# A change to a kernel

A Trainium2 kernel in Tile for eight cores. Each change is traced through the code before it is run; then its result is given, and at the end why.

## The inputs

From the reference program:

~~~python
D_MODEL = 1024
BATCH = 1
SEQ = 256
DEPTH = 1
MIX_WIDTH = D_MODEL
HEAD_DIM = 64
ATTN_WIDTH = MIX_WIDTH // 2
N_ATTN_HEADS = ATTN_WIDTH // HEAD_DIM
CONV_WIDTH = MIX_WIDTH - ATTN_WIDTH
CONV_GROUPS = 8
CONV_KERNEL = 31
MOBA_BLOCK = 256
MOBA_TOPK = 3
Q_CHUNK = 32
N_BUCKETS = 32
MAX_DISTANCE = 1024
FFN_HIDDEN = 2816
FFN_CONV = 3
EPS = 1e-6
NEG = -1e30
kernel_name = "hymba_moba_conformer_convffn_adaln"
_drawn_inputs = setup_float32
def setup_float32(seed: int = 0) -> dict:
    key = jax.random.key(0)
    ks = jax.random.split(key, 20)
    D, F = D_MODEL, FFN_HIDDEN
    n_in = 3 * ATTN_WIDTH + 2 * CONV_WIDTH
    nrm = jax.random.normal
    f32 = jnp.float32
    return {
        "x": nrm(ks[0], (BATCH, SEQ, D), f32),
        "c": nrm(ks[1], (BATCH, D), f32),
        "rel_bias": 0.5 * nrm(ks[2], (N_ATTN_HEADS, N_BUCKETS), f32),
        "ada_w": 0.5 * D ** -0.5 * nrm(ks[3], (DEPTH, D, 6 * D), f32),
        "ada_b": 0.02 * nrm(ks[4], (DEPTH, 6 * D), f32),
        "norm1_g": 1.0 + 0.05 * nrm(ks[5], (DEPTH, D), f32),
        "w_in": D ** -0.5 * nrm(ks[6], (DEPTH, D, n_in), f32),
        "q_norm_g": 1.0 + 0.05 * nrm(ks[7], (DEPTH, HEAD_DIM), f32),
        "k_norm_g": 1.0 + 0.05 * nrm(ks[8], (DEPTH, HEAD_DIM), f32),
        "conv_dw_w": CONV_KERNEL ** -0.5 * nrm(ks[9], (DEPTH, CONV_KERNEL, CONV_WIDTH), f32),
        "conv_dw_b": 0.02 * nrm(ks[10], (DEPTH, CONV_WIDTH), f32),
        "conv_norm_g": 1.0 + 0.05 * nrm(ks[11], (DEPTH, CONV_WIDTH), f32),
        "conv_norm_b": 0.02 * nrm(ks[12], (DEPTH, CONV_WIDTH), f32),
        "w_out": MIX_WIDTH ** -0.5 * nrm(ks[13], (DEPTH, MIX_WIDTH, D), f32),
        "norm2_g": 1.0 + 0.05 * nrm(ks[14], (DEPTH, D), f32),
        "w_up": D ** -0.5 * nrm(ks[15], (DEPTH, D, 2 * F), f32),
        "ffn_dw_w": FFN_CONV ** -0.5 * nrm(ks[16], (DEPTH, FFN_CONV, 2 * F), f32),
        "ffn_dw_b": 0.02 * nrm(ks[17], (DEPTH, 2 * F), f32),
        "w_down": F ** -0.5 * nrm(ks[18], (DEPTH, F, D), f32),
    }
def setup_float32(seed=0):
    import zlib
    import numpy as np
    out = dict(_drawn_inputs(seed))
    spreads = {}
    factors = {'rel_bias': 2.933,
     'ada_b': 2.775,
     'norm1_g': 6.585,
     'q_norm_g': 8.0,
     'k_norm_g': 8.0,
     'conv_dw_b': 8.0,
     'conv_norm_g': 7.189,
     'conv_norm_b': 29.733,
     'norm2_g': 3.757,
     'ffn_dw_b': 8.0}
    for name, (base, spread) in spreads.items():
        noise = np.random.default_rng([zlib.crc32(name.encode()), seed]).standard_normal(out[name].shape)
        drawn = base * np.exp(spread * noise) if base else spread * noise
        out[name] = __import__('jax').numpy.asarray(drawn.astype(out[name].dtype))
    for name, factor in factors.items():
        out[name] = (out[name] * factor).astype(out[name].dtype)
    return out
def setup_inputs():
    return {k: jnp.asarray(v).astype(jnp.bfloat16) for k, v in setup_float32(0).items()}
~~~

## The kernel

This version passes the check below. Parts that the changes do not touch are left out, as marked.

~~~python
import numpy as np
import concourse.bass as bass
from concourse import mybir
AF = mybir.ActivationFunctionType
ALU = mybir.AluOpType
AX = mybir.AxisListType
BF = mybir.dt.bfloat16
FH = mybir.dt.float16
F32 = mybir.dt.float32
ALL8 = ("core_a", "core_b", "hbm")
BUCKET_STARTS = [0, 1, 2, 3, 4, 5, 6, 7, 8, 9, 10, 11, 12, 13, 14, 15, 16, 21, 27, 35, 46, 59, 77, 99, 128, 166, 216]
EPS = 1e-6
def input_shard_spec():
    return {
# ... lines 15 to 22 left out
        "w_down": (None, ALL8, None),
# ... lines 24 to 35 left out
def kernel(tc, ins, outs):
    nc = tc.nc
    out = outs[0]
    V, S, G, T, SP = nc.vector, nc.scalar, nc.gpsimd, nc.tensor, nc.sync
    pid = SP.partition_id()
    oh_dram = nc.inline_tensor(_onehot(), name="t5_onehot")
    rank_dram = nc.inline_tensor(np.repeat(np.eye(8, dtype=np.float32)[:, None, :], 128, axis=1), name="rank_onehot")
    eye_dram = nc.inline_tensor(_eye(), name="eye128")
    ET = mybir.EngineType
    with tc.sbuf_pool(name="sb", bufs=1) as sb, tc.psum_pool(name="ps", bufs=1) as pp, tc.tile_pool(name="dr", bufs=1, space=bass.MemoryType.DRAM) as dr:
        with tc.manual_schedule(engines={ET.PE, ET.Activation, ET.DVE, ET.Pool, ET.SP}):
            body(tc, ins, out, V, S, G, T, SP, pid, sb, pp, dr, oh_dram, rank_dram, eye_dram)
def body(tc, ins, out, V, S, G, T, SP, pid, sb, pp, dr, oh_dram, rank_dram, eye_dram):
    def st(shape, dt, name):
        return sb.tile(shape, dt, name=name)
    def mm(name):
        return pp.tile([128, 512], F32, name=name, tag="mm", bufs=6)
    def sm(name):
        return pp.tile([128, 512], F32, name=name, tag="sm", bufs=2)
    def after(inst, *earlier):
        for e in earlier:
            tc.add_manual_dep(inst.ins, e.ins.name, mybir.DependencyInfo(mybir.DependencyClass.Sync, mybir.DependencyReason.DATA), reason="order")
        return inst
    c_t = st([128, 1], BF, "c_t")
    ada = st([128, 6144], BF, "ada")
    x_t = st([128, 2, 1024], BF, "x_t")
    eyeb = st([128, 128], BF, "eyeb")
    win = st([128, 8, 5, 64], BF, "win")
    stg1 = st([56, 128], BF, "stg1")
    stgA = st([16, 128], BF, "stgA")
    stgB = st([128, 128], BF, "stgB")
    stg3 = st([4, 704], BF, "stg3")
    oh = st([33, 384], BF, "oh")
    relc = st([33, 1], BF, "relc")
    rk = st([128, 8], F32, "rk")
    xo = st([128, 2, 128], BF, "xo")
    wout = st([128, 8, 128], BF, "wout")
    wupf = st([128, 5664], BF, "wup")
    wup = wupf[:, 0:5632].rearrange("p (k j n) -> p k j n", k=8, j=2)
    wdn = st([128, 3, 1024], BF, "wdn")
    m1s = st([128, 16], F32, "m1s")
    m1r = st([128, 8, 16], F32, "m1r")
    m2s = st([128, 32], F32, "m2s")
    m2r = st([128, 8, 32], F32, "m2r")
    ys = st([128, 256], BF, "ys")
    yr = st([128, 8, 256], BF, "yr")
    zs = st([128, 256], BF, "zs")
    zr = st([128, 8, 256], BF, "zr")
    qs = st([128, 2], F32, "qs")
    qr = st([128, 8, 2], F32, "qr")
    CH = ((0, 128), (128, 64), (192, 64))
    ZC = ((0, 96), (96, 96), (192, 64))
    PT = ((0, 192), (192, 64))
    hs = [st([128, 8, n], BF, f"hs{i}") for i, (_, n) in enumerate(CH)]
    hr = [st([128, 8, n], BF, f"hr{i}") for i, (_, n) in enumerate(CH)]
    fs = [st([n, 128], BF, f"fs{i}") for i, (_, n) in enumerate(CH)]
    fr = [st([n, 8, 128], BF, f"fr{i}") for i, (_, n) in enumerate(CH)]
    onef = st([128, 256], FH, "onef")
    V.memset(onef[:], 1.0)
    V.memset(relc[32:33, :], -1e30)
    V.memset(stgA[0:1, 0:64], 0.0)
    V.memset(stgB[:], 0.0)
    SP.dma_start(out=ada[:, 0:1024], in_=ins["ada_w"][0, :, 0:1024])
    S.dma_start(out=c_t[:], in_=ins["c"][0].rearrange("(p o) -> p o", o=1))
    S.preload_act_table_set("natural_log_exp_and_others")
    SP.dma_start(out=ada[:, 1024:2048], in_=ins["ada_w"][0, :, 1024:2048])
    S.dma_start(out=x_t[:, 0, :], in_=ins["x"][0, 0:128, :])
    SP.dma_start(out=x_t[:, 1, :], in_=ins["x"][0, 128:256, :])
    wi = ins["w_in"][0].rearrange("(k p) (j n) -> p k j n", p=128, j=5)[:, :, :, bass.ds(pid * 64, 64)]
    S.dma_start(out=eyeb[:], in_=eye_dram[:])
    S.dma_start(out=stg1[0:48, :], in_=ins["ada_b"][0].rearrange("(r f) -> r f", f=128))
    SP.dma_start(out=win[:, :, 2, :], in_=wi[:, :, 1, :])
    G.dma_start(out=stg1[48:56, :], in_=ins["norm1_g"][0].rearrange("(r f) -> r f", f=128))
    G.dma_start(out=oh[:], in_=oh_dram[:])
    G.dma_start(out=relc[0:32, :], in_=ins["rel_bias"][0].rearrange("(p o) -> p o", o=1))
    G.dma_start(out=stgA[0:1, 64:128], in_=ins["conv_dw_w"][0, 0:1, :])
    G.dma_start(out=stgA[1:16, :].rearrange("s (two c) -> s two c", two=2), in_=ins["conv_dw_w"][0, 1:31, :].rearrange("(s two) c -> s two c", two=2))
    fpar = st([128, 6, 4], F32, "fpar")
    mhalf = st([128, 2], F32, "mhalf")
    G.memset(fpar[:], 0.0)
# ... lines 116 to 122 stand in the diff
    yn = st([128, 2, 128], BF, "yn")
    cw = st([128, 16, 128], FH, "cw")
    bd = st([128, 128], BF, "bd")
# ... lines 126 to 139 stand in the diff
    V.memset(yn[:, :, 64:128], 0.0)
    V.memset(cw[:, :, 0:64], 0.0)
    V.memset(ok1[:], 1.0 / 1024)
    V.memset(ainp[:, 0:32], 0.0)
# ... lines 144 to 155 stand in the diff
        replica_groups=[list(range(8))],
        shared_outs=[m1r[:], m2r[:], yr[:], zr[:], qr[:], *[t[:] for t in hr], *[t[:] for t in fr]],
        sems=14,
    ) as cc:
        sems = cc.sems
        def send(dst, src, i):
            n = cc.remote_dma_broadcast_einops(dst, src, remote_sem=sems[i], repeat="R p f -> S p R f")
            cc.wait_inc(sems[i], n, acquire=[dst])
        ce = st([128, 1], F32, "ce")
        cs = st([128, 1], FH, "cs")
        S.activation(ce[:], c_t[:], AF.Exp, scale=-1.0)
        V.tensor_scalar(out=ce[:], in0=ce[:], scalar1=1.0, scalar2=None, op0=ALU.add)
        V.reciprocal(ce[:], ce[:])
        V.tensor_tensor(out=cs[:], in0=c_t[:], in1=ce[:], op=ALU.mult)
        warm(14)
        psm = sm("psm")
        for i in range(16):
            T.matmul(psm[:, i:i + 1], lhsT=ada[:, i * 128:(i + 1) * 128], rhs=cs[:], start=True, stop=True)
        warm(6)
# ... lines 175 to 184 stand in the diff
        G.dma_start(out=stgB[4:5, 64:128], in_=ins["conv_norm_b"][:])
        ps4 = sm("ps4")
        T.matmul(ps4[:, 0:384], lhsT=relc[:, 0:1].broadcast_to([33, 128]), rhs=oh[:], start=True, stop=True)
        par = st([128, 56], F32, "par")
        hpA = st([128, 16], BF, "hpA")
        cenf = st([128, 128], FH, "cenf")
        cen = cenf[:, 64:128]
        G.memset(cenf[:, 0:64], 0.0)
        ps1 = sm("ps1")
        T.matmul(ps1[:, 64:80], lhsT=stgA[:], rhs=eyeb[0:16, 0:16], start=True, stop=True)
        T.matmul(ps1[:, 0:56], lhsT=stg1[:], rhs=eyeb[0:56, 0:56], start=True, stop=True)
        warm(10)
        sq = st([128, 2, 512], BF, "sq")
        sv = st([128, 2, 512], BF, "sv")
        ss = st([128, 2, 2], F32, "ss")
        rx = st([128, 2], F32, "rx")
        dgx = st([128, 2, 128], FH, "dgx")
        for a in range(2):
            S.activation(sq[:, a, :], x_t[:, a, 0:512], AF.Square, accum_out=ss[:, 0, a:a + 1])
            V.scalar_tensor_tensor(out=sv[:, a, :], in0=x_t[:, a, 512:1024], scalar=1.0, in1=x_t[:, a, 512:1024], op0=ALU.mult, op1=ALU.mult, accum_out=ss[:, 1, a:a + 1])
        tb = st([128, 384], BF, "tb")
        S.activation(tb[:], ps4[:, 0:384], AF.Copy)
        tdr = dr.tile([128 * 384], BF, name="tdr")
        SP.dma_start(out=tdr[:].rearrange("(p f) -> p f", f=384), in_=tb[:])
        V.tensor_tensor(out=rx[:], in0=ss[:, 0, :], in1=ss[:, 1, :], op=ALU.add)
        V.tensor_copy(par[:], ps1[:, 0:56])
        S.activation(rx[:], rx[:], AF.Ln, scale=1.0 / 1024, bias=epst[:])
        S.activation(rx[:], rx[:], AF.Exp, scale=-0.5)
# ... lines 213 to 236 stand in the diff
        SP.dma_start(out=stgB[5:13, :], in_=ins["norm2_g"][0].rearrange("(r f) -> r f", f=128))
        wo = ins["w_out"][0]
        SP.dma_start(out=wout[0:64, :, :], in_=wo[0:512, :].rearrange("(r p) n -> p r n", p=64))
        SP.dma_start(out=stg3[0:3, :].rearrange("k (j n) -> k j n", j=2), in_=ins["ffn_dw_w"][0].rearrange("k (j n) -> k j n", j=2)[:, :, bass.ds(pid * 352, 352)])
        SP.dma_start(out=stg3[3:4, :].rearrange("k (j n) -> k j n", j=2), in_=ins["ffn_dw_b"][:].rearrange("k (j n) -> k j n", j=2)[:, :, bass.ds(pid * 352, 352)])
        biasT = st([128, 256], BF, "biasT")
        SP.dma_start(out=biasT[:], in_=tdr[127:127 + 128 * 383].rearrange("(p f) -> p f", f=383)[:, 0:256])
        SP.dma_start(out=ada[:, 4096:6144], in_=ins["ada_w"][0, :, 4096:6144])
        SP.dma_start(out=wout[64:128, :, :], in_=wo[512:1024, :].rearrange("(r p) n -> p r n", p=64))
        SP.dma_start(out=rk[:], in_=rank_dram[bass.ds(pid, 1), :, :].rearrange("o p f -> p (o f)"))
        SP.dma_start(out=xo[:], in_=ins["x"][0].rearrange("(a p) d -> p a d", p=128)[:, :, bass.ds(pid * 128, 128)])
        wu = ins["w_up"][0].rearrange("(k p) (j n) -> p k j n", p=128, j=2)[:, :, :, bass.ds(pid * 352, 352)]
        SP.dma_start(out=wup[:, :, 1, :], in_=wu[:, :, 1, :])
        SP.dma_start(out=wup[:, :, 0, :], in_=wu[:, :, 0, :])
# ... lines 251 to 317 stand in the diff
        T.matmul(psT[:, 256:384], lhsT=oneb[:], rhs=dn[:, 1, :], start=False, stop=True)
        pT = st([128, 384], BF, "pT")
        crs = st([128, 256], F32, "crs")
        S.activation(csq[64:128, :], psC[64:128, 0:256], AF.Square, bias=cbb[64:128, :])
        S.activation(pT[:], psT[:, 0:384], AF.Exp)
        pv = sm("pv")
        T.matmul(pv[:, 0:256], lhsT=o64[:], rhs=csq[:], start=True, stop=True)
# ... lines 325 to 350 stand in the diff
        send(yr[64:128, :, :], ys[64:128, :], 2)
        MI = (128, 128, 96)
        psf = sm("psf")
        for j in range(2):
            for i in range(3):
                m = MI[i]
                T.matmul(psf[0:m, (j * 3 + i) * 4:(j * 3 + i + 1) * 4], lhsT=stg3[:, j * 352 + i * 128:j * 352 + i * 128 + m], rhs=eyeb[0:4, 0:4], start=True, stop=True)
        for i in range(3):
            S.activation(fpar[0:MI[i], i:6:3, :], psf[0:MI[i], 0:24].rearrange("p (j c) -> p j c", c=4)[:, i:6:3, :], AF.Copy)
# ... lines 360 to 373 stand in the diff
        gs = st([128, 1], F32, "gs")
        V.tensor_tensor(out=gsel[:], in0=mod[:, 16:48].rearrange("p (a b) -> p a b", a=4), in1=rk[:].rearrange("p (o b) -> p o b", o=1).broadcast_to([128, 4, 8]), op=ALU.mult)
        V.tensor_reduce(out=gown[:], in_=gsel[:], op=ALU.add, axis=AX.X)
        V.tensor_tensor(out=gs[:], in0=gown[:, 0:1], in1=gown[:, 2:3], op=ALU.mult)
        xoT = st([128, 256], F32, "xoT")
# ... lines 379 to 384 stand in the diff
        nB = st([128, 6], F32, "nB")
        V.memset(nB[:], 0.0)
        def shift(j):
            for i in range(3):
# ... lines 389 to 397 stand in the diff
            for r in range(8):
                T.matmul(psO[c][:, 0:n], lhsT=wout[:, r, :], rhs=yr[:, r, lo:lo + n], start=(r == 0), stop=(r == 7))
            V.scalar_tensor_tensor(out=zs[:, lo:lo + n], in0=psO[c][:, 0:n], scalar=gs[:], in1=xs[:, lo:lo + n], op0=ALU.mult, op1=ALU.add)
            send(zr[:, :, lo:lo + n], zs[:, lo:lo + n], (4, 10, 13)[c])
        for c, (lo, n) in enumerate(ZC):
            V.scalar_tensor_tensor(out=x2f[:, lo:lo + n], in0=psO[c][:, 0:n], scalar=gown[:, 0:1], in1=xoT[:, lo:lo + n], op0=ALU.mult, op1=ALU.add)
        x2h = st([128, 256], FH, "x2h")
        sq2 = st([128, 256], BF, "sq2")
# ... lines 406 to 434 stand in the diff
        psU, pd = {}, {}
        G3, U3 = [(1, i) for i in range(3)], [(0, i) for i in range(3)]
        order = [U3[0], G3[0], U3[1], G3[1], U3[2], G3[2]]
        ut = [[st([128, PT[a][1]], F32, f"ut{a}{i}") for i in range(6)] for a in range(2)]
        def up(a, j, i, lo=None, n=None):
            if (a, j, i) not in psU:
                psU[a, j, i] = mm(f"pu{a}{j}{i}")
            if lo is None:
                lo, n = PT[a]
            o = lo - PT[a][0]
            for k in range(8):
                w0 = k * 704 + j * 352 + i * 128
                T.matmul(psU[a, j, i][:, o:o + n], lhsT=wupf[:, w0:w0 + 128], rhs=zr[:, k, lo:lo + n], start=(k == 0), stop=(k == 7))
        def scale(a, j, i):
            m, jj = MI[i], j * 3 + i
            lo, n = PT[a]
            V.tensor_tensor(out=hb[0:m, jj, 2 + lo:2 + lo + n], in0=psU[a, j, i][0:m, 0:n], in1=rbc[0:m, lo:lo + n], op=ALU.mult)
        def conv3(a, j, i):
            m, jj = MI[i], j * 3 + i
            lo, n = PT[a]
            pc = (mm, sm)[j](f"pc{a}{jj}")
            for k in range(3):
                T.matmul(pc[:, 0:n], lhsT=fdg[0:m, jj, k, :], rhs=hb[0:m, jj, k + lo:k + lo + n], start=(k == 0), stop=(k == 2))
            if j == 1:
                S.activation(sg[a][i][0:m, :], pc[0:m, 0:n], AF.Silu, bias=bp[0:m, jj:jj + 1])
            else:
                V.scalar_tensor_tensor(out=hid[a][i][0:m, :], in0=pc[0:m, 0:n], scalar=bp[0:m, jj:jj + 1], in1=sg[a][i][0:m, :], op0=ALU.add, op1=ALU.mult)
        def tapu(a, i):
            m = MI[i]
            lo, n = PT[a]
            t = ut[a][i][0:m, :]
            if (a, i) in DVE_TAPS:
                S.activation(t, hb[0:m, i, 2 + lo:2 + lo + n], AF.Identity, scale=fpar[0:m, i, 2:3], bias=bp[0:m, i:i + 1])
                for k in (1, 0):
                    V.scalar_tensor_tensor(out=t, in0=hb[0:m, i, k + lo:k + lo + n], scalar=fpar[0:m, i, k:k + 1], in1=t, op0=ALU.mult, op1=ALU.add)
            elif (a, i) in POOL_TAPS:
                w = ut[a][i + 3][0:m, :]
                S.activation(t, hb[0:m, i, 2 + lo:2 + lo + n], AF.Identity, scale=fpar[0:m, i, 2:3], bias=bp[0:m, i:i + 1])
                for k in (1, 0):
                    G.tensor_scalar(out=w, in0=hb[0:m, i, k + lo:k + lo + n], scalar1=fpar[0:m, i, k:k + 1], scalar2=None, op0=ALU.mult)
                    G.tensor_tensor(out=t, in0=t, in1=w, op=ALU.add)
        def gate(a, i):
            m = MI[i]
            V.tensor_tensor(out=hid[a][i][0:m, :], in0=ut[a][i][0:m, :], in1=sg[a][i][0:m, :], op=ALU.mult)
        DORD = ((1,2,0),(1,2,0),(0,1,2))
        def down(c, q):
            i = DORD[c][q]
            m = MI[i]
            lo, n = CH[c]
            a = c // 2
            lo -= PT[a][0]
            for hf in range(2):
                if (c, hf) not in pd:
                    pd[c, hf] = (mm, mm, sm)[c](f"pd{c}{hf}")
                for s in range(4):
                    d = hf * 512 + s * 128
                    T.matmul(pd[c, hf][:, s * n:(s + 1) * n], lhsT=wdn[0:m, i, d:d + 128], rhs=hid[a][i][0:m, lo:lo + n], start=(q == 0 and s == 0), stop=(q == 2 and s == 3))
        def ship(c):
            n = CH[c][1]
            for hf in range(2):
                dst = hs[c][:, hf * 4:(hf + 1) * 4, :].rearrange("p s f -> p (s f)")
                if hf == (0, 0, 1)[c]:
                    S.activation(dst, pd[c, hf][:, 0:4 * n], AF.Copy)
                else:
# ... lines 499 to 506 stand in the diff
            up(0, j, i)
        pq = sm("pq")
        T.matmul(pq[:, 0:256], lhsT=onef[:, 0:128], rhs=dr2[:].rearrange("p a b -> p (a b)"), start=True, stop=True)
        S.activation(rbc[:], pq[:, 0:256], AF.Copy)
        for j, i in order[4:]:
            up(0, j, i)
        g, u = G3, U3
        def tail_u(a, i):
            if (a, i) in DVE_TAPS + POOL_TAPS:
                gate(a, i)
            else:
                conv3(a, 0, i)
        DVE_TAPS = ((0,2),)
        POOL_TAPS = ((0,0),)
        plan = (
            (scale, 0, *u[0]), (tapu, 0, 0), (scale, 0, *g[0]), (scale, 0, *g[1]), (scale, 0, *u[1]), (scale, 0, *g[2]), (scale, 0, *u[2]),
            (conv3, 0, *g[0]), (conv3, 0, *g[1]), (tail_u, 0, 1), (up, 1, *u[0]), (scale, 1, *u[0]), (up, 1, *g[0]), (scale, 1, *g[0]), (tapu, 0, 2),
            (conv3, 0, *g[2]), (up, 1, *u[1]), (up, 1, *g[1]), (scale, 1, *u[1]), (tail_u, 0, 2), (scale, 1, *g[1]), (up, 1, *u[2]), (up, 1, *g[2]),
            (tail_u, 0, 0), (scale, 1, *u[2]), (scale, 1, *g[2]),
            (down, 0, 0), (down, 0, 1), (conv3, 1, *g[0]), (tail_u, 1, 0), (down, 0, 2), (ship, 0), (conv3, 1, *g[1]), (tail_u, 1, 1),
            (down, 1, 0), (conv3, 1, *g[2]), (tail_u, 1, 2), (down, 1, 1), (down, 1, 2), (ship, 1),
            (down, 2, 0), (down, 2, 1), (down, 2, 2), (ship, 2),
        )
        for f, *args in plan:
            f(*args)
        for c, (lo, n) in enumerate(CH):
            pf = mm(f"pf{c}")
            T.matmul(pf[0:n, 0:128], lhsT=x2h[:, lo:lo + n], rhs=eyeb[:], start=True, stop=False)
            for r in range(8):
                T.matmul(pf[0:n, 0:128], lhsT=hr[c][:, r, :], rhs=dg2[:], start=False, stop=(r == 7))
            last = V.tensor_copy(fs[c][:], pf[0:n, 0:128])
            send(fr[c][:], fs[c][:], (8, 9, 12)[c])
        for a, (lo, n) in enumerate(CH):
            after(SP.dma_start(out=out[0, lo:lo + n, :], in_=fr[a][:].rearrange("p r f -> p (r f)")), last)
~~~

## The check

Each version is built for the chip and then run in the instruction-level simulator with its race detector on. The run must end, and the outputs must be finite and agree with the reference within bounds. A version can fail by a data race, a semaphore race, a deadlock, NaN or inf, wrong values, a read of memory that it has not written, or a refusal by the build. The simulator fills memory that was never written with NaN and refuses most reads of bytes that still belong to an earlier tile. Tile gives a tile its slot at its first write; tiles of one tag take their slots in the order in which the code first writes them, while other ready work may be reordered; a deadlock over slots is found when the kernel is built. The race detector takes semaphore waits and drains, with what follows from them, as order. Queue order serves between TensorE's matmuls and transposes, except in the row-tile case below; on another engine it does not order a compute instruction's write after an earlier compute instruction's read, whatever the distance. It also counts as data races, when nothing orders them, two engines on one PSUM bank and 32-partition quadrant, reads included; two matmuls from different row tiles of one tiling mode into one bank and quadrant; and two Pool instructions in which different Q7 cores both read or both write the same 16 partitions, the cores being counted from each operand's start partition. A wait on an engine's compute instruction covers its earlier compute instructions. Most reads of SBUF or PSUM bytes last written under another tensor's name are refused, padding included.

## Change 1, to the kernel above

~~~diff
--- before.py
+++ after.py
@@ -116,7 +116,6 @@
     G.memset(mhalf[:], -0.5)
     o64 = st([128, 128], BF, "o64")
     csq = st([128, 256], BF, "csq")
-    sqq = st([128, 256], BF, "sqq")
     qk = st([128, 2, 256], FH, "qk")
     cvb = st([128, 1], FH, "cvb")
     v_t = st([128, 2, 128], BF, "v_t")
@@ -126,14 +125,11 @@
     oneb = st([128, 128], BF, "oneb")
     ok1 = st([128, 1], BF, "ok1")
     epst = st([128, 1], F32, "epst")
-    lnb = st([128, 1], F32, "lnb")
-    lsc = st([128, 1], F32, "lsc")
     ainp = st([128, 288], FH, "ainp")
     V.memset(epst[:], EPS)
     V.memset(oneb[:], 1.0)
     V.memset(o64[:], 1.0 / 64)
     V.memset(csq[0:64, :], 0.0)
-    V.memset(sqq[64:128, :], 0.0)
     V.memset(qk[64:128, :, :], 0.0)
     V.memset(cvb[0:64, :], 0.0)
     V.memset(v_t[:, :, 64:128], 1.0)
@@ -144,12 +140,9 @@
     G.memset(wupf[:, 5632:5664], 0.0)
     V.memset(bd[:], 0.0)
     V.memset(bd[0:64, 0:64], 1.0 / 64)
-    V.memset(lnb[0:64, :], EPS)
-    V.memset(lnb[64:128, :], 1.0)
-    V.memset(lsc[0:64, :], -0.5)
-    V.memset(lsc[64:128, :], -1.0)
-    def warm(n, w=256):
-        p = mm("warm")
+    V.memset(bd[64:128, 64:128], 1.0 / 64)
+    def warm(n, w=256, p=None):
+        p = mm("warm") if p is None else p
         for _ in range(n):
             T.matmul(p[:, 0:w], lhsT=onef[:, 0:128], rhs=onef[:, 0:w], start=True, stop=True)
     with tc.collective(
@@ -175,10 +168,10 @@
         m1 = V.tensor_copy(m1s[:], psm[:, 0:16])
         send(m1r[:], m1s[:], 0)
         after(SP.dma_start(out=win[:, :, 3, :], in_=wi[:, :, 4, :]), m1)
-        SP.dma_start(out=win[:, :, 0, :], in_=wi[:, :, 0, :])
-        SP.dma_start(out=win[:, :, 1, :], in_=wi[:, :, 3, :])
+        SP.dma_start(out=win[:, :, 0, :], in_=wi[:, :, 3, :])
+        SP.dma_start(out=win[:, :, 1, :], in_=wi[:, :, 0, :])
         SP.dma_start(out=win[:, :, 4, :], in_=wi[:, :, 2, :])
-        G.dma_start(out=stgB[0:1, 0:64], in_=ins["q_norm_g"][:])
+        G.dma_start(out=stgB[0:1, 64:128], in_=ins["q_norm_g"][:])
         G.dma_start(out=stgB[1:2, 0:64], in_=ins["k_norm_g"][:])
         G.dma_start(out=stgB[2:3, 64:128], in_=ins["conv_dw_b"][:])
         G.dma_start(out=stgB[3:4, 64:128], in_=ins["conv_norm_g"][:])
@@ -213,24 +206,24 @@
         mod = st([128, 48], F32, "mod")
         s1 = st([128, 8], F32, "s1")
         V.tensor_reduce(out=mod[:, 0:16], in_=m1r[:].rearrange("p r c -> p c r"), op=ALU.add, axis=AX.X)
-        for a in range(2):
-            V.tensor_scalar(out=dgx[:, a, :], in0=eyeb[:], scalar1=rx[:, a:a + 1], scalar2=None, op0=ALU.mult)
-        V.tensor_tensor(out=mod[:, 0:16], in0=mod[:, 0:16], in1=par[:, 0:16], op=ALU.add)
-        V.scalar_tensor_tensor(out=s1[:], in0=mod[:, 8:16], scalar=1.0, in1=par[:, 48:56], op0=ALU.add, op1=ALU.mult)
-        V.tensor_copy(hpA[:], ps1[:, 64:80])
         for h in range(2):
             V.tensor_scalar(out=cen[h * 64:(h + 1) * 64, :], in0=eyeb[h * 64:(h + 1) * 64, h * 64:(h + 1) * 64], scalar1=-1.0 / 64, scalar2=None, op0=ALU.add)
-        V.tensor_copy(bd[64:128, 64:128], eyeb[64:128, 64:128])
+        V.tensor_tensor(out=mod[:, 0:16], in0=mod[:, 0:16], in1=par[:, 0:16], op=ALU.add)
+        V.tensor_copy(hpA[:], ps1[:, 64:80])
+        V.scalar_tensor_tensor(out=s1[:], in0=mod[:, 8:16], scalar=1.0, in1=par[:, 48:56], op0=ALU.add, op1=ALU.mult)
+        for a in range(2):
+            V.tensor_scalar(out=dgx[:, a, :], in0=eyeb[:], scalar1=rx[:, a:a + 1], scalar2=None, op0=ALU.mult)
         G.tensor_tensor(out=cw[:, :, 64:128], in0=cen.rearrange("p (o b) -> p o b", o=1).broadcast_to([128, 16, 64]), in1=hpA[:].rearrange("p (a o) -> p a o", o=1).broadcast_to([128, 16, 64]), op=ALU.mult)
         pst = [mm(f"pst{g}") for g in range(4)]
-        for k in range(8):
+        KO = (2, 0, 3, 1, 6, 4, 7, 5)
+        for k in KO:
             for a in range(2):
                 T.matmul(pst[k // 2][:, (k % 2) * 256 + a * 128:(k % 2) * 256 + (a + 1) * 128], lhsT=x_t[:, a, k * 128:(k + 1) * 128], rhs=dgx[:, a, :], start=True, stop=True)
         xn = st([128, 8, 256], FH, "xn")
-        for k in range(8):
+        for k in KO:
             src = pst[k // 2][:, (k % 2) * 256:(k % 2 + 1) * 256]
             if k // 2 % 2 == 0:
-                V.tensor_scalar(out=xn[:, k, :], in0=src, scalar1=s1[:, k:k + 1], scalar2=mod[:, k:k + 1], op0=ALU.mult, op1=ALU.add)
+                V.scalar_tensor_tensor(out=xn[:, k, :], in0=src, scalar=s1[:, k:k + 1], in1=mod[:, k:k + 1].broadcast_to([128, 256]), op0=ALU.mult, op1=ALU.add)
             else:
                 S.activation(xn[:, k, :], src, AF.Identity, scale=s1[:, k:k + 1], bias=mod[:, k:k + 1])
         SP.dma_start(out=ada[:, 2048:4096], in_=ins["ada_w"][0, :, 2048:4096])
@@ -251,67 +244,65 @@
         psK, psQ = mm("psK"), mm("psQ")
         def proj(ps, lo, ks):
             for k in ks:
-                T.matmul(ps[:, 0:256], lhsT=win[:, k, lo:lo + 2, :].rearrange("p a b -> p (a b)"), rhs=xn[:, k, :], start=(k == 0), stop=(k == 7))
+                T.matmul(ps[:, 0:256], lhsT=win[:, k, lo:lo + 2, :].rearrange("p a b -> p (a b)"), rhs=xn[:, k, :], start=(k == KO[0]), stop=(k == KO[7]))
         ke = st([128, 256], BF, "ke")
         rke = st([128, 256], F32, "rke")
-        rq = st([64, 256], F32, "rq")
-        e1 = st([128, 256], F32, "e1")
+        e1 = st([64, 256], F32, "e1")
         for k in range(0, 8, 2):
-            proj(psK, 2, range(k, k + 2))
-            warm(1, 128)
-        S.activation(e1[64:128, :], psK[64:128, 0:256], AF.Exp, scale=-1.0)
+            proj(psK, 2, KO[k:k + 2])
+            warm(1, 128, psQ)
+        S.activation(e1[:], psK[64:128, 0:256], AF.Exp, scale=-1.0)
         S.activation(ke[0:64, :], psK[0:64, 0:256], AF.Square)
-        V.tensor_scalar(out=ke[64:128, :], in0=e1[64:128, :], scalar1=1e30, scalar2=None, op0=ALU.min)
-        proj(psQ, 0, range(5))
-        pmK = sm("pmK")
-        T.matmul(pmK[:, 0:256], lhsT=bd[:], rhs=ke[:], start=True, stop=True)
-        S.activation(rke[:], pmK[:, 0:256], AF.Ln, bias=lnb[:])
-        proj(psQ, 0, range(5, 8))
-        S.activation(rke[:], rke[:], AF.Exp, scale=lsc[:])
-        S.activation(sqq[0:64, :], psQ[0:64, 0:256], AF.Square)
+        V.tensor_scalar(out=e1[:], in0=e1[:], scalar1=1e30, scalar2=1.0, op0=ALU.min, op1=ALU.add)
+        V.reciprocal(e1[:], e1[:])
+        proj(psQ, 0, KO)
+        S.activation(ke[64:128, :], psQ[64:128, 0:256], AF.Square)
+        V.tensor_tensor(out=ainp[64:128, 30:286], in0=psQ[0:64, 0:256], in1=e1[:], op=ALU.mult)
+        V.tensor_tensor(out=ainp[0:64, 31:287], in0=psQ[0:64, 0:256], in1=e1[:], op=ALU.mult)
+        psV, psS, psT, psC = mm("psV"), mm("psS"), mm("psT"), mm("psC")
+        for a in range(2):
+            for k in range(8):
+                T.matmul(psV[:, a * 64:(a + 1) * 64], lhsT=xn[:, k, a * 128:(a + 1) * 128], rhs=win[:, k, 4, :], start=(k == 0), stop=(k == 7))
         hpB = st([128, 13], F32, "hpB")
         ps2 = sm("ps2")
-        gq = st([64, 1], F32, "gq")
+        gq = st([128, 1], F32, "gq")
         cbb = st([128, 1], F32, "cbb")
-        psS, psT, psV = mm("psS"), mm("psT"), mm("psV")
         T.matmul(ps2[:, 0:13], lhsT=stgB[:], rhs=eyeb[:, 0:13], start=True, stop=True)
         V.tensor_copy(hpB[:], ps2[:, 0:13])
-        V.tensor_scalar(out=gq[:], in0=hpB[0:64, 0:1], scalar1=0.125, scalar2=None, op0=ALU.mult)
+        V.tensor_scalar(out=gq[64:128, :], in0=hpB[64:128, 0:1], scalar1=0.125, scalar2=None, op0=ALU.mult)
         V.tensor_copy(cvb[64:128, :], hpB[64:128, 2:3])
-        for a in range(2):
-            for k in range(8):
-                T.matmul(psV[:, a * 64:(a + 1) * 64], lhsT=xn[:, k, a * 128:(a + 1) * 128], rhs=win[:, k, 4, :], start=(k == 0), stop=(k == 7))
+        pm = sm("pm")
+        T.matmul(pm[:, 0:256], lhsT=bd[:], rhs=ke[:], start=True, stop=True)
+        S.activation(rke[:], pm[:, 0:256], AF.Ln, bias=epst[:])
+        S.activation(rke[:], rke[:], AF.Exp, scale=-0.5)
+        def mod2(js):
+            for i in js:
+                T.matmul(ps2[:, 32 + i:33 + i], lhsT=ada[:, 2048 + i * 128:2048 + (i + 1) * 128], rhs=cs[:], start=True, stop=True)
+        mod2(range(16))
+        V.scalar_tensor_tensor(out=qk[0:64, 0, :], in0=psK[0:64, 0:256], scalar=hpB[0:64, 1:2], in1=rke[0:64, :], op0=ALU.mult, op1=ALU.mult)
+        V.scalar_tensor_tensor(out=qk[0:64, 1, :], in0=psQ[64:128, 0:256], scalar=gq[64:128, :], in1=rke[64:128, :], op0=ALU.mult, op1=ALU.mult)
+        V.tensor_copy(cbb[64:128, :], ps2[64:128, 16:17])
+        S.activation(v_t[:, :, 0:64], psV[:, 0:128].rearrange("p (a b) -> p a b", a=2), AF.Copy)
+        def conv(js):
+            for j in js:
+                T.matmul(psC[:, 0:256], lhsT=cw[:, j, :], rhs=ainp[:, 2 * j:2 * j + 256], start=(j == 0), stop=(j == 15))
+        conv(range(4))
+        T.matmul(ps2[:, 16:17], lhsT=cenf[:], rhs=cvb[:], start=True, stop=True)
         T.matmul(psS[:, 0:128], lhsT=biasT[:, 0:128], rhs=eyeb[:], start=True, stop=False)
         T.matmul(psS[:, 128:256], lhsT=biasT[:, 128:256], rhs=eyeb[:], start=False, stop=False)
         T.matmul(psS[:, 256:384], lhsT=biasT[:, 0:128], rhs=eyeb[:], start=False, stop=False)
         T.matmul(psT[:, 0:256], lhsT=eyeb[:], rhs=biasT[:, 0:256], start=True, stop=False)
         T.matmul(psT[:, 256:384], lhsT=eyeb[:], rhs=biasT[:, 0:128], start=False, stop=False)
-        T.matmul(ps2[:, 16:17], lhsT=cenf[:], rhs=cvb[:], start=True, stop=True)
-        pmQ = sm("pmQ")
-        T.matmul(pmQ[:, 0:256], lhsT=o64[:], rhs=sqq[:], start=True, stop=True)
-        S.activation(rq[:], pmQ[0:64, 0:256], AF.Ln, bias=epst[0:64, :])
-        S.activation(rq[:], rq[:], AF.Exp, scale=-0.5)
-        V.tensor_tensor(out=ainp[64:128, 30:286], in0=psQ[64:128, 0:256], in1=rke[64:128, :], op=ALU.mult)
-        V.tensor_tensor(out=ainp[0:64, 31:287], in0=psQ[64:128, 0:256], in1=rke[64:128, :], op=ALU.mult)
-        V.scalar_tensor_tensor(out=qk[0:64, 0, :], in0=psK[0:64, 0:256], scalar=hpB[0:64, 1:2], in1=rke[0:64, :], op0=ALU.mult, op1=ALU.mult)
-        V.tensor_copy(cbb[64:128, :], ps2[64:128, 16:17])
-        V.scalar_tensor_tensor(out=qk[0:64, 1, :], in0=psQ[0:64, 0:256], scalar=gq[:], in1=rq[:], op0=ALU.mult, op1=ALU.mult)
-        S.activation(v_t[:, :, 0:64], psV[:, 0:128].rearrange("p (a b) -> p a b", a=2), AF.Copy)
-        psC = mm("psC")
-        def conv(js):
-            for j in js:
-                T.matmul(psC[:, 0:256], lhsT=cw[:, j, :], rhs=ainp[:, 2 * j:2 * j + 256], start=(j == 0), stop=(j == 15))
-        warm(2)
-        conv(range(8))
+        conv(range(4, 8))
         T.matmul(psS[:, 0:128], lhsT=qk[:, 1, 0:128], rhs=qk[:, 0, 0:128], start=False, stop=False)
         T.matmul(psS[:, 128:384], lhsT=qk[:, 1, 128:256], rhs=qk[:, 0, :], start=False, stop=True)
-        conv(range(8, 16))
         T.matmul(psT[:, 0:256], lhsT=qk[:, 0, 0:128], rhs=qk[:, 1, :], start=False, stop=False)
         T.matmul(psT[:, 256:384], lhsT=qk[:, 0, 128:256], rhs=qk[:, 1, 128:256], start=False, stop=False)
+        conv(range(8, 16))
         nm = st([128, 2], F32, "nm")
         dn = st([128, 2, 128], BF, "dn")
         V.tensor_reduce(out=nm[:, 0:1], in_=psS[:, 0:128], op=ALU.max, axis=AX.X, negate=True)
-        V.tensor_scalar(out=dn[:, 0, :], in0=eyeb[:], scalar1=nm[:, 0:1], scalar2=None, op0=ALU.mult)
+        G.tensor_scalar(out=dn[:, 0, :], in0=eyeb[:], scalar1=nm[:, 0:1], scalar2=None, op0=ALU.mult)
         V.tensor_reduce(out=nm[:, 1:2], in_=psS[:, 128:384], op=ALU.max, axis=AX.X, negate=True)
         V.tensor_scalar(out=dn[:, 1, :], in0=eyeb[:], scalar1=nm[:, 1:2], scalar2=None, op0=ALU.mult)
         T.matmul(psT[:, 0:256], lhsT=oneb[:], rhs=dn[:].rearrange("p a b -> p (a b)"), start=False, stop=False)
@@ -325,26 +316,21 @@
         S.activation(crs[64:128, :], pv[64:128, 0:256], AF.Ln, bias=epst[64:128, :])
         S.activation(crs[64:128, :], crs[64:128, :], AF.Exp, scale=-0.5)
         S.preload_act_table_set("silu_and_others")
-        psY, psL = mm("psY"), sm("psL")
-        psm2 = mm("psm2")
-        for i in range(16):
-            T.matmul(psm2[:, i:i + 1], lhsT=ada[:, 2048 + i * 128:2048 + (i + 1) * 128], rhs=cs[:], start=True, stop=True)
+        psY, psL = mm("psY"), mm("psL")
         T.matmul(psY[:, 0:65], lhsT=pT[:, 0:128], rhs=v_t[:, 0, 0:65], start=True, stop=True)
         T.matmul(psY[:, 65:130], lhsT=pT[:, 128:256], rhs=v_t[:, 0, 0:65], start=True, stop=False)
         T.matmul(psY[:, 65:130], lhsT=pT[:, 256:384], rhs=v_t[:, 1, 0:65], start=False, stop=True)
-        for i in range(16, 32):
-            T.matmul(psm2[:, i:i + 1], lhsT=ada[:, 2048 + i * 128:2048 + (i + 1) * 128], rhs=cs[:], start=True, stop=True)
+        mod2(range(16, 32))
         rl = st([128, 2], F32, "rl")
         V.reciprocal(rl[:], psY[:, 0:130].rearrange("p (a c) -> p a c", a=2)[:, :, 64])
-        for a in range(2):
-            V.tensor_scalar(out=yn[:, a, 0:64], in0=psY[:, a * 65:a * 65 + 64], scalar1=rl[:, a:a + 1], scalar2=None, op0=ALU.mult)
-        m2c = V.tensor_copy(m2s[:], psm2[:, 0:32])
+        V.tensor_tensor(out=yn[:, :, 0:64], in0=psY[:, 0:130].rearrange("p (a c) -> p a c", a=2)[:, :, 0:64], in1=rl[:].rearrange("p (a o) -> p a o", o=1).broadcast_to([128, 2, 64]), op=ALU.mult)
+        V.tensor_copy(m2s[:], ps2[:, 32:64])
         send(m2r[:], m2s[:], 3)
-        after(SP.dma_start(out=wdn[0:96, 2, :], in_=ins["w_down"][0, 256:352, :]), m2c)
         cz = st([128, 256], F32, "cz")
         V.scalar_tensor_tensor(out=cz[64:128, :], in0=psC[64:128, 0:256], scalar=cbb[64:128, :], in1=crs[64:128, :], op0=ALU.add, op1=ALU.mult)
         for a in range(2):
             T.matmul(psL[:, a * 128:(a + 1) * 128], lhsT=yn[:, a, :], rhs=eyeb[:], start=True, stop=True)
+        warm(8)
         V.tensor_copy(ys[0:64, :], psL[0:64, 0:256])
         send(yr[0:64, :, :], ys[0:64, :], 1)
         S.activation(ys[64:128, :], cz[64:128, :], AF.Silu, scale=hpB[64:128, 3:4], bias=hpB[64:128, 4:5])
@@ -360,14 +346,12 @@
         fdg = st([128, 6, 3, 128], BF, "fdg")
         for j in (3, 4, 5, 1, 2, 0):
             G.tensor_tensor(out=fdg[:, j, :, :], in0=eyeb[:].rearrange("p (o b) -> p o b", o=1).broadcast_to([128, 3, 128]), in1=fpar[:, j, 0:3].rearrange("p (a o) -> p a o", o=1).broadcast_to([128, 3, 128]), op=ALU.mult)
-        warm(8)
         psx = sm("psx")
         for a in range(2):
             T.matmul(psx[:, 128 + a * 128:128 + (a + 1) * 128], lhsT=xo[:, a, :], rhs=eyeb[:], start=True, stop=True)
         V.tensor_reduce(out=mod[:, 16:48], in_=m2r[:].rearrange("p r c -> p c r"), op=ALU.add, axis=AX.X)
         V.tensor_tensor(out=mod[:, 16:48], in0=mod[:, 16:48], in1=par[:, 16:48], op=ALU.add)
         sh2 = st([128, 8], FH, "sh2")
-        V.tensor_copy(sh2[:], mod[:, 24:32])
         V.scalar_tensor_tensor(out=mod[:, 32:40], in0=mod[:, 32:40], scalar=1.0, in1=hpB[:, 5:13], op0=ALU.add, op1=ALU.mult)
         gsel = st([128, 4, 8], F32, "gsel")
         gown = st([128, 4], F32, "gown")
@@ -379,6 +363,7 @@
         S.activation(xoT[:], psx[:, 128:384], AF.Copy)
         xs = st([128, 256], F32, "xs")
         V.tensor_scalar(out=xs[:], in0=xoT[:], scalar1=gown[:, 2:3], scalar2=None, op0=ALU.mult)
+        V.tensor_copy(sh2[:], mod[:, 24:32])
         dg2 = st([128, 128], FH, "dg2")
         V.tensor_scalar(out=dg2[:], in0=eyeb[:], scalar1=gown[:, 3:4], scalar2=None, op0=ALU.mult)
         psB = sm("psB")
@@ -389,9 +374,9 @@
                 m = MI[i]
                 for k in range(8):
                     T.matmul(psB[0:m, j * 3 + i:j * 3 + i + 1], lhsT=wup[:, k, j, i * 128:i * 128 + m], rhs=sh2[:, k:k + 1], start=(k == 0), stop=(k == 7))
-        warm(5)
+        warm(3)
         shift(0)
-        warm(3)
+        warm(1)
         psO = [mm(f"psO{c}") for c in range(3)]
         x2f = st([128, 256], F32, "x2f")
         for c, (lo, n) in enumerate(ZC):
@@ -406,29 +391,7 @@
         S.activation(sq2[:], x2f[:], AF.Square)
         V.tensor_copy(x2h[:], x2f[:])
         shift(1)
-        warm(7)
-        psr = sm("psr")
-        for a in range(2):
-            T.matmul(psr[:, a:a + 1], lhsT=sq2[:, a * 128:(a + 1) * 128], rhs=ok1[:], start=True, stop=True)
-        V.tensor_scalar(out=qs[:], in0=psr[:, 0:2], scalar1=EPS / 8, scalar2=None, op0=ALU.add)
-        send(qr[:], qs[:], 5)
-        for i in range(3):
-            V.tensor_scalar(out=nB[0:MI[i], i:6:3], in0=psB[0:MI[i], i:6:3], scalar1=-1.0, scalar2=None, op0=ALU.mult)
-        hb = st([128, 6, 258], BF, "hb")
-        for h in range(2):
-            V.tensor_copy(hb[:, :, h], nB[:])
-        wsum = st([128, 6], F32, "wsum")
-        bp = st([128, 6], F32, "bp")
-        V.tensor_reduce(out=wsum[:], in_=fpar[:, :, 0:3], op=ALU.add, axis=AX.X)
-        V.tensor_tensor(out=bp[:], in0=wsum[:], in1=nB[:], op=ALU.mult)
-        V.tensor_tensor(out=bp[:], in0=fpar[:, :, 3], in1=bp[:], op=ALU.subtract)
-        r2 = st([128, 2], F32, "r2")
-        dr2 = st([128, 2, 128], FH, "dr2")
-        r2r = V.tensor_reduce(out=r2[:], in_=qr[:].rearrange("p r c -> p c r"), op=ALU.add, axis=AX.X)
-        after(SP.dma_start(out=wdn[:, 0:2, :], in_=ins["w_down"][0, 0:256, :].rearrange("(k p) n -> p k n", p=128)), r2r)
-        G.tensor_tensor(out=r2[:], in0=r2[:], in1=mhalf[:], op=ALU.pow)
-        for a in range(2):
-            V.tensor_scalar(out=dr2[:, a, :], in0=eyeb[:], scalar1=r2[:, a:a + 1], scalar2=None, op0=ALU.mult)
+        warm(2)
         rbc = st([128, 256], F32, "rbc")
         hid = [[st([128, PT[a][1]], BF, f"hid{a}{i}") for i in range(3)] for a in range(2)]
         sg = [[st([128, PT[a][1]], BF, f"sg{a}{i}") for i in range(3)] for a in range(2)]
@@ -499,8 +462,31 @@
                     V.tensor_copy(dst, pd[c, hf][:, 0:4 * n])
             n = cc.remote_dma_broadcast_einops(hr[c][:], hs[c][:], remote_sem=sems[(6, 7, 11)[c]], rearrange="R P S F -> S P R F")
             cc.wait_inc(sems[(6, 7, 11)[c]], n, acquire=[hr[c][:]])
-        for j, i in order[:2]:
-            up(0, j, i, *ZC[0])
+        up(0, *order[0], *ZC[0])
+        psr = sm("psr")
+        for a in range(2):
+            T.matmul(psr[:, a:a + 1], lhsT=sq2[:, a * 128:(a + 1) * 128], rhs=ok1[:], start=True, stop=True)
+        V.tensor_scalar(out=qs[:], in0=psr[:, 0:2], scalar1=EPS / 8, scalar2=None, op0=ALU.add)
+        send(qr[:], qs[:], 5)
+        for i in range(3):
+            V.tensor_scalar(out=nB[0:MI[i], i:6:3], in0=psB[0:MI[i], i:6:3], scalar1=-1.0, scalar2=None, op0=ALU.mult)
+        hb = st([128, 6, 258], BF, "hb")
+        for h in range(2):
+            V.tensor_copy(hb[:, :, h], nB[:])
+        wsum = st([128, 6], F32, "wsum")
+        bp = st([128, 6], F32, "bp")
+        V.tensor_reduce(out=wsum[:], in_=fpar[:, :, 0:3], op=ALU.add, axis=AX.X)
+        V.tensor_tensor(out=bp[:], in0=wsum[:], in1=nB[:], op=ALU.mult)
+        V.tensor_tensor(out=bp[:], in0=fpar[:, :, 3], in1=bp[:], op=ALU.subtract)
+        r2 = st([128, 2], F32, "r2")
+        dr2 = st([128, 2, 128], FH, "dr2")
+        r2r = V.tensor_reduce(out=r2[:], in_=qr[:].rearrange("p r c -> p c r"), op=ALU.add, axis=AX.X)
+        after(SP.dma_start(out=wdn[0:96, 2, :], in_=ins["w_down"][0, 256:352, :]), r2r)
+        after(SP.dma_start(out=wdn[:, 0:2, :], in_=ins["w_down"][0, 0:256, :].rearrange("(k p) n -> p k n", p=128)), r2r)
+        G.tensor_tensor(out=r2[:], in0=r2[:], in1=mhalf[:], op=ALU.pow)
+        for a in range(2):
+            V.tensor_scalar(out=dr2[:, a, :], in0=eyeb[:], scalar1=r2[:, a:a + 1], scalar2=None, op0=ALU.mult)
+        up(0, *order[1], *ZC[0])
         for j, i in order[:2]:
             up(0, j, i, *ZC[1])
         for j, i in order[2:4]:
~~~

### Trace

1. Hunks in order.
 - Tiles: `sqq`, `lnb` and `lsc` go, with their memsets. `bd[64:128, 64:128]` becomes 1/64. `warm` gains an optional tile `p`.
 - Loads: `win` slot 0 takes w_in group 3, slot 1 takes group 0. `q_norm_g` goes to `stgB[0:1, 64:128]`.
 - `cen`, `s1`, `dgx` and `hpA` are reordered. The transposes and `xn` follow `KO`. Half of the `xn` writes become `scalar_tensor_tensor`.
 - Projection: psQ holds the conv value in partitions 0 to 63 and q in 64 to 127. `e1` is [64, 256]. One norm matmul `pm` (tag sm) replaces pmK and pmQ. `mod2` writes `ps2` columns 32 to 63. The bias, conv and score matmuls are reordered, and the `cbb` copy and the matmul into `ps2[:, 16:17]` both move. The first `dn` write goes to Pool.
 - Attention tail: `psL` moves to tag mm, `psm2` disappears, `m2s` reads `ps2[:, 32:64]`, the `yn` write is merged, and `warm(8)` moves.
 - FFN: the `sh2` copy moves, warm counts shrink, and the `psr`, `hb`, `bp`, `r2` block moves after the first `up`. One `wdn` load now follows `r2r`.

2. Removed tiles. `sqq` was read only by the removed pmQ matmul, `lnb` and `lsc` only by the removed activations, and `rq` only by the removed q path. `o64` still feeds `pv`. No printed line keeps a removed name, so this closes.

3. Does the new layout of `win` agree with its readers? Slots 0 and 1 are now (conv value, q), slots 2 and 3 are (k, conv gate), and slot 4 is v. `proj(psQ, 0, KO)` puts the value in rows 0 to 63 and q in rows 64 to 127. `ke[64:128, :]` squares psQ rows 64 to 127, and `ainp` multiplies `psQ[0:64]` by `e1`. The q gain arrives in `hpB[64:128, 0:1]`, because `stgB` columns become partitions in `ps2`. `gq[64:128, :]` is written from there and only those rows are read. Consistent.

4. Do the accumulation flags survive `KO`? `KO` is (2, 0, 3, 1, 6, 4, 7, 5). The first psK matmul has k = 2 and start set; the last has k = 5 and stop set. The slices `KO[0:2]`, `KO[2:4]`, `KO[4:6]` and `KO[6:8]` cover all eight. `warm(1, 128, psQ)` writes psQ columns 0 to 127 with start set, in another bank than psK. Afterwards `proj(psQ, 0, KO)` begins with start at k = 2 over columns 0 to 255, which overwrites the warm data. Closed.

5. Are the new operands legal? `scalar_tensor_tensor(out=xn..., in0=src, ..., in1=mod...)` has one PSUM tensor, and the Trainium skill's PSUM page allows a VectorE instruction one PSUM tensor input. The `ainp` writes pair PSUM psQ with SBUF `e1`. `qk[0:64, 1, :]` pairs PSUM psQ rows 64 to 127 with SBUF `gq` and `rke` on rows 64 to 127. The merged `yn` pairs psY with `rl`. The Pool `dn` write reads `eyeb` and `nm`, both SBUF. All legal.

6. Sigmoid values: `e1` is exp of the negated gate, clamped at 1e30, plus 1, then inverted. An infinity becomes 1e30 first, so the reciprocal is finite. `rke` uses `epst` and scale -0.5 on all 128 rows; `bd` averages 64 rows per half. Closed.

7. The sm tag has two slots. First writes run psm, ps4, ps1, ps2, pm, pv, psf. psm takes slot A and ps4 slot B. ps1 follows psm in A after `m1s`. ps2 follows ps4 in B after `tb`. pm takes A after `hpA` and `par`. pv takes A after the Ln that reads pm, while ps2 stays in B until `m2s`. No cycle arises. Note that slot B was written in columns 0 to 383 under the name ps4.

8. The mm tag has six slots. The four pst tiles plus psK and psQ fill them. psV, psC, psS and psT take the pst slots, all read by the `xn` writes. psY and psL find free slots in those of psV, psK and psQ, the last two after the `qk` writes. The next `warm(8)` tile can take the one of these that is left or psS's slot. Closed without a cycle.

9. `ps2` column by column. The program order of the new text is:
 - `T.matmul(ps2[:, 0:13], lhsT=stgB[:], rhs=eyeb[:, 0:13], start=True, stop=True)` writes columns 0 to 12.
 - `mod2(range(16))` writes `ps2[:, 32 + i:33 + i]`: i = 0 gives column 32, i = 7 gives 39, i = 15 gives 47.
 - `V.tensor_copy(cbb[64:128, :], ps2[64:128, 16:17])` reads column 16.
 - `conv(range(4))`, then `T.matmul(ps2[:, 16:17], lhsT=cenf[:], rhs=cvb[:], start=True, stop=True)` writes column 16.

10. Is there any earlier write of `ps2` column 16? In the kernel before the change the cenf matmul came ahead of the `cbb` copy. The diff removes that matmul and adds it only after `conv(range(4))`. The copy is removed from its old place and added above it. The remaining matmuls into ps2 are `mod2(range(16, 32))`, columns 48 to 63, much later. Nothing writes column 16 before the copy.

11. Could the dependency tracking turn the order round? Dependencies follow the traced order: a read traced before a write becomes a write-after-read edge, so the cenf matmul waits for the copy. The copy waits only for earlier accesses to ps2. It also sits on the Vector queue behind the `qk` writes, while the matmul sits behind `conv(range(4))`. No schedule gives the copy the new value.

12. What does the copy find? Column 16 of slot B last held ps4, written by `T.matmul(ps4[:, 0:384], ...)`, with its bytes under ps4's name. By the check such a read is refused. Had the slot been fresh, the bytes would be NaN as never written; either way it is a read of bytes that ps2 has not written. Clearing bits by start=True touches no data, as the Trainium skill's PSUM page states.

13. FFN hunk. `up(0, *order[0], *ZC[0])` takes one mm slot. `psr` uses the sm slot that psx leaves after `xoT`, with psB in the other until `nB` is written. `hb`, `bp` and `nB` exist before `scale` and `tapu` run, since the plan runs later. `sh2` is written before `shift(0)`, and `mod[:, 24:32]` is not changed by the 32:40 update. The moved `wdn` loads wait on `r2r` and precede `down`. No fault here.

14. Weighing: the other hunks hold together. The `cbb` copy of `ps2[64:128, 16:17]` precedes the only write of that column on every schedule. No build refusal or deadlock was found ahead of it. The forecast is a refused read of bytes belonging to an earlier tile.

Verdict before the run: it reads memory that it has not written, or goes out of bounds (chance of passing: 3 in 100).

### Result

The version read memory that it had not written, or went out of bounds.

~~~text
concourse.bass_interp.WorkerFailure: Worker process crashed during simulation: 1 (exit code 1), 2 (exit code 1), 3 (exit code 1), 4 (exit code 1), 5 (exit code 1), 6 (exit code 1), 7 (exit code 1), 8 (exit code 1)
Worker 1 raised RuntimeError: Attempt to read data for psum tensor ps2_397 (id: 17) accessed memory that's potentially conflicting with
- ps4_254 (line 54, id: 4)
(The other workers' errors are in this exception's `raised`, and on stderr.)
~~~

## Trying a fix

Steps 9 to 12 already found it: worker 1's message names `ps2_397` (id 17) as the tile read and `ps4_254` (line 54, id 4) as the owner of the old bytes, and the `cbb` copy of `ps2[64:128, 16:17]` is that read. It must follow the `cenf` matmul.

~~~diff
--- before.py
+++ after.py
@@ -282,5 +282,4 @@
         V.scalar_tensor_tensor(out=qk[0:64, 0, :], in0=psK[0:64, 0:256], scalar=hpB[0:64, 1:2], in1=rke[0:64, :], op0=ALU.mult, op1=ALU.mult)
         V.scalar_tensor_tensor(out=qk[0:64, 1, :], in0=psQ[64:128, 0:256], scalar=gq[64:128, :], in1=rke[64:128, :], op0=ALU.mult, op1=ALU.mult)
-        V.tensor_copy(cbb[64:128, :], ps2[64:128, 16:17])
         S.activation(v_t[:, :, 0:64], psV[:, 0:128].rearrange("p (a b) -> p a b", a=2), AF.Copy)
         def conv(js):
@@ -289,4 +288,5 @@
         conv(range(4))
         T.matmul(ps2[:, 16:17], lhsT=cenf[:], rhs=cvb[:], start=True, stop=True)
+        V.tensor_copy(cbb[64:128, :], ps2[64:128, 16:17])
         T.matmul(psS[:, 0:128], lhsT=biasT[:, 0:128], rhs=eyeb[:], start=True, stop=False)
         T.matmul(psS[:, 128:256], lhsT=biasT[:, 128:256], rhs=eyeb[:], start=False, stop=False)
~~~

The copy now reads column 16 after the only matmul that writes it, and `cbb` is still filled before `csq` uses it. The matmul needs `cenf`, `cvb` and, by queue order, `ainp`; all are issued earlier, so no cycle arises. No tile or slot is added, and `ps2` already lives until `m2s`. The remaining risk is a second fault behind the first in this large change, such as the slot order or the moved FFN block; none was found. Chance of passing: 88 in 100.

The patched version passed the check.

The pass confirms that the whole change builds and runs with the copy behind its producer. It does not test any other hunk alone, and the patched version was not run on a chip. The patch cures the fault and keeps the matmul's new place behind `conv(range(4))`. It gives up only the copy's place ahead of that matmul, an order that the data forbids anyway. No other printed read of `ps2` needs mending.

## Why change 1 failed

Tile takes dependencies from the traced order, so a read that stands ahead of its producer is tied only to earlier accesses, and the producer is made to wait for the read. The stated check refuses most reads of bytes last written under another tensor's name, the `cbb` copy's included. In the first passing kernel the `cenf` matmul stood ahead of the `cbb` copy, which made a true read-after-write edge.

A chip would be harmed (not run): `cbb` would hold leftover PSUM data from `ps4` and then feed `csq` and `cz`.

The trace in hindsight. The forecast was right, and for the right cause. Steps 9 and 10 decided it by listing the columns of `ps2` by hand; step 11 excluded a reordering. The message names `ps4` as the owner of the old bytes, as step 12 said and the slot walk of step 7 predicted. Step 8's choice of slot for the `warm(8)` tile was left open, and nothing rested on it. The patched version differs from the failing one only in the place of the copy, and it passed, which supports step 14's clearing of the other hunks in this simulator.

To carry over. When a change reorders matmuls and copies that share one PSUM tile, list for each read the columns written earlier in the text under that tile's name, because a read traced before its producer is ordered ahead of it.
